# Pool engine's start condition for clearing the compression buffers that reuse the x-staging area

A Trainium2 kernel in raw Bass, reviewed for correctness before it was run.

## The reference

~~~python
import jax
import jax.numpy as jnp
from jax import lax
import numpy as np
D_MODEL = 1024
BATCH = 1
SEQ = 1024
DEPTH = 1
DEC_BATCH = 8
DEC_SEQ = 8
PAST_LEN = 1024
PAGE_SIZE = 128
HEAD_DIM = 64
NSA_HEADS = 8
NSA_KV_HEADS = 2
NSA_GROUP = NSA_HEADS // NSA_KV_HEADS
NSA_W = NSA_HEADS * HEAD_DIM
NSA_KV_W = NSA_KV_HEADS * HEAD_DIM
CMP_LEN = 32
CMP_STRIDE = 16
CMP_HID = 128
SLC_BLOCK = 64
SLC_TOPK = 16
WINDOW = 512
RET_HEADS = 4
RET_W = RET_HEADS * HEAD_DIM
RET_CHUNK = 64
MEM_HEADS = 4
MEM_W = MEM_HEADS * HEAD_DIM
N_MEM = 256
MIX_W = NSA_W + RET_W + MEM_W
IN_SIZES = (NSA_W, 2 * NSA_KV_W, 2 * NSA_KV_W, 2 * NSA_KV_W, 3 * NSA_HEADS, NSA_W, RET_W, RET_W, RET_W, RET_W, MEM_W, MEM_W)
IN_W = 2 * NSA_W + 6 * NSA_KV_W + 3 * NSA_HEADS + 4 * RET_W + 2 * MEM_W
Q_BLOCK = 128
ROPE_BASE = 10000.0
EPS = 1e-6
NEG_INF = -1e30
SCALE = HEAD_DIM ** -0.5
kernel_name = 'hymba_nsa_retention_decoder_step'
def rmsnorm(x, g):
    xf = x.astype(jnp.float32)
    y = xf * lax.rsqrt(jnp.mean(xf * xf, axis=-1, keepdims=True) + EPS)
    return (y * g.astype(jnp.float32)).astype(x.dtype)
def masked_softmax(s, mask):
    s = jnp.where(mask, s.astype(jnp.float32), NEG_INF)
    m = jnp.max(s, axis=-1, keepdims=True)
    e = jnp.where(mask, jnp.exp(s - m), 0.0)
    return e / jnp.maximum(jnp.sum(e, axis=-1, keepdims=True), 1e-30)
def rope(x, pos):
    half = HEAD_DIM // 2
    inv = ROPE_BASE ** (-jnp.arange(half, dtype=jnp.float32) / half)
    ang = pos.astype(jnp.float32)[:, None] * inv[None, :]
    cos = jnp.cos(ang)[None, :, None, :]
    sin = jnp.sin(ang)[None, :, None, :]
    xf = x.astype(jnp.float32)
    x1, x2 = xf[..., :half], xf[..., half:]
    return jnp.concatenate([x1 * cos - x2 * sin, x1 * sin + x2 * cos], axis=-1).astype(x.dtype)
def split_cols(h):
    cuts = np.cumsum(np.array(IN_SIZES))[:-1].tolist()
    return jnp.split(h, cuts, axis=-1)
def mixer_inputs(x, ln_g, w_in):
    B, T = x.shape[:2]
    h = rmsnorm(x, ln_g) @ w_in
    q_n, kv_c, kv_s, kv_w, g_n, z_n, q_r, k_r, v_r, z_r, q_m, z_m = split_cols(h)
    kvs = lambda a: a.reshape(B, T, 2, NSA_KV_HEADS, HEAD_DIM)
    heads = lambda a, n: a.reshape(B, T, n, HEAD_DIM)
    gates = jax.nn.sigmoid(g_n.astype(jnp.float32)).reshape(B, T, 3, NSA_KV_HEADS, NSA_GROUP, 1)
    return (heads(q_n, NSA_HEADS), kvs(kv_c), kvs(kv_s), kvs(kv_w), gates, z_n,
            heads(q_r, RET_HEADS), heads(k_r, RET_HEADS), heads(v_r, RET_HEADS), z_r,
            heads(q_m, MEM_HEADS), z_m)
def nsa_compress(kv, comp):
    pe, w1, b1, w2 = comp
    B, L = kv.shape[:2]
    nch = L // CMP_STRIDE
    ch = kv[:, :nch * CMP_STRIDE].reshape(B, nch, CMP_STRIDE, 2, NSA_KV_HEADS, HEAD_DIM)
    pe_r = pe.reshape(2, 2, CMP_STRIDE, HEAD_DIM)
    w1_r = w1.reshape(2, 2, CMP_STRIDE, HEAD_DIM, CMP_HID)
    pe_lo = pe_r[:, 0].transpose(1, 0, 2)[:, :, None, :]
    pe_hi = pe_r[:, 1].transpose(1, 0, 2)[:, :, None, :]
    lo = jnp.einsum('bcpvkd,vpdh->bcvkh', ch[:, :-1] + pe_lo, w1_r[:, 0])
    hi = jnp.einsum('bcpvkd,vpdh->bcvkh', ch[:, 1:] + pe_hi, w1_r[:, 1])
    h = jax.nn.gelu(lo + hi + b1[None, None, :, None, :])
    return jnp.einsum('bcvkh,vhd->bcvkd', h, w2)
def nsa_cmp_attend(q, t, kc, vc):
    nc = kc.shape[1]
    end = jnp.arange(nc) * CMP_STRIDE + CMP_LEN - 1
    s = jnp.einsum('bqkgd,bckd->bkgqc', q, kc) * SCALE
    p = masked_softmax(s, end[None, :] <= t[:, None])
    o = jnp.einsum('bkgqc,bckd->bqkgd', p.astype(vc.dtype), vc)
    return o, p.sum(axis=2)
def slc_importance(imp, nb):
    r = SLC_BLOCK // CMP_STRIDE
    need = r * nb + 1
    lead = [(0, 0)] * (imp.ndim - 1)
    pp = jnp.pad(imp, lead + [(1, 0)])
    cur = pp.shape[-1]
    if cur >= need:
        pp = pp[..., :need]
    else:
        pp = jnp.pad(pp, lead + [(0, need - cur)])
    return pp[..., :r * nb].reshape(pp.shape[:-1] + (nb, r)).sum(-1) + pp[..., r::r]
def gathered_attend(qb, kg, vg, mask):
    s = jnp.einsum('bqkgd,bkqsd->bkgqs', qb, kg) * SCALE
    p = masked_softmax(s, mask[:, :, None])
    return jnp.einsum('bkgqs,bkqsd->bqkgd', p.astype(vg.dtype), vg)
def window_attend(qb, t, kw, vw, kpos):
    s = jnp.einsum('bqkgd,bskd->bkgqs', qb, kw) * SCALE
    mask = (kpos[None, :] <= t[:, None]) & (kpos[None, :] > t[:, None] - WINDOW) & (kpos[None, :] >= 0)
    p = masked_softmax(s, mask)
    return jnp.einsum('bkgqs,bskd->bqkgd', p.astype(vw.dtype), vw)
def nsa_prompt(q, kv_c, kv_s, kv_w, gates, comp):
    B, T = q.shape[:2]
    nb = T // SLC_BLOCK
    k_top = min(SLC_TOPK, nb)
    kvc = nsa_compress(kv_c, comp)
    kc, vc = kvc[:, :, 0], kvc[:, :, 1]
    sel = kv_s.reshape(B, nb, SLC_BLOCK, 2, NSA_KV_HEADS, HEAD_DIM).transpose(3, 0, 4, 1, 2, 5)
    ks, vs = sel[0], sel[1]
    kw = jnp.pad(kv_w, ((0, 0), (WINDOW, 0), (0, 0), (0, 0), (0, 0)))
    qg = q.reshape(B, T, NSA_KV_HEADS, NSA_GROUP, HEAD_DIM)
    blk = jnp.arange(nb)
    bi = jnp.arange(B)[:, None, None]
    hi = jnp.arange(NSA_KV_HEADS)[None, :, None]
    def query_block(q0):
        qb = lax.dynamic_slice_in_dim(qg, q0, Q_BLOCK, axis=1)
        gb = lax.dynamic_slice_in_dim(gates, q0, Q_BLOCK, axis=1)
        t = q0 + jnp.arange(Q_BLOCK)
        o_c, imp = nsa_cmp_attend(qb, t, kc, vc)
        score = slc_importance(imp, nb)
        cur = (t // SLC_BLOCK)[:, None]
        forced = (blk[None, :] == 0) | (blk[None, :] == cur) | (blk[None, :] == cur - 1)
        valid = blk[None, :] * SLC_BLOCK <= t[:, None]
        score = jnp.where(forced, jnp.inf, jnp.where(valid, score, -jnp.inf))
        top_s, idx = lax.top_k(score, k_top)
        flat = idx.reshape(B, NSA_KV_HEADS, Q_BLOCK * k_top)
        kg = ks[bi, hi, flat].reshape(B, NSA_KV_HEADS, Q_BLOCK, k_top * SLC_BLOCK, HEAD_DIM)
        vg = vs[bi, hi, flat].reshape(B, NSA_KV_HEADS, Q_BLOCK, k_top * SLC_BLOCK, HEAD_DIM)
        kpos = (idx[..., None] * SLC_BLOCK + jnp.arange(SLC_BLOCK)).reshape(B, NSA_KV_HEADS, Q_BLOCK, k_top * SLC_BLOCK)
        ok = jnp.broadcast_to((top_s > -jnp.inf)[..., None], idx.shape + (SLC_BLOCK,)).reshape(kpos.shape)
        o_s = gathered_attend(qb, kg, vg, (kpos <= t[None, None, :, None]) & ok)
        wb = lax.dynamic_slice_in_dim(kw, q0, WINDOW + Q_BLOCK, axis=1)
        kpos_w = q0 - WINDOW + jnp.arange(WINDOW + Q_BLOCK)
        o_w = window_attend(qb, t, wb[:, :, 0], wb[:, :, 1], kpos_w)
        return gb[:, :, 0] * o_c + gb[:, :, 1] * o_s + gb[:, :, 2] * o_w
    o = lax.map(query_block, jnp.arange(0, T, Q_BLOCK))
    return o.transpose(1, 0, 2, 3, 4, 5).reshape(B, T, NSA_W)
def nsa_sample(q, kv_c, kv_s, kv_w, gates, comp, pool_cmp, pool_slc, win_buf, page_table):
    DB, S = q.shape[:2]
    t = PAST_LEN + jnp.arange(S)
    qg = q.reshape(DB, S, NSA_KV_HEADS, NSA_GROUP, HEAD_DIM)
    past_c = pool_cmp[page_table].reshape(DB, PAST_LEN, 2, NSA_KV_HEADS, HEAD_DIM)
    kvc = nsa_compress(jnp.concatenate([past_c, kv_c], axis=1), comp)
    o_c, imp = nsa_cmp_attend(qg, t, kvc[:, :, 0], kvc[:, :, 1])
    nbp = PAST_LEN // SLC_BLOCK
    score = slc_importance(imp, nbp)
    blk = jnp.arange(nbp)
    score = jnp.where((blk == 0) | (blk == nbp - 1), jnp.inf, score)
    k_top = min(SLC_TOPK - 1, nbp)
    _, idx = lax.top_k(score, k_top)
    bpp = PAGE_SIZE // SLC_BLOCK
    phys = page_table[jnp.arange(DB)[:, None, None, None], idx // bpp]
    rows = (idx % bpp)[..., None] * SLC_BLOCK + jnp.arange(SLC_BLOCK)
    hidx = jnp.arange(NSA_KV_HEADS)[None, :, None, None, None]
    g = pool_slc[phys[..., None], rows, :, hidx]
    nk = k_top * SLC_BLOCK
    kg = g[..., 0, :].reshape(DB, NSA_KV_HEADS, S, nk, HEAD_DIM)
    vg = g[..., 1, :].reshape(DB, NSA_KV_HEADS, S, nk, HEAD_DIM)
    k_new, v_new = kv_s[:, :, 0], kv_s[:, :, 1]
    s_past = jnp.einsum('bqkgd,bkqsd->bkgqs', qg, kg)
    s_new = jnp.einsum('bqkgd,bjkd->bkgqj', qg, k_new)
    s = jnp.concatenate([s_past, s_new], axis=-1) * SCALE
    causal = jnp.arange(S)[None, :] <= jnp.arange(S)[:, None]
    mask = jnp.concatenate([jnp.ones((S, nk), dtype=bool), causal], axis=-1)
    p = masked_softmax(s, mask)
    o_s = (jnp.einsum('bkgqs,bkqsd->bqkgd', p[..., :nk].astype(vg.dtype), vg)
           + jnp.einsum('bkgqj,bjkd->bqkgd', p[..., nk:].astype(v_new.dtype), v_new))
    buf = jnp.concatenate([win_buf, kv_w], axis=1)
    wb = win_buf.shape[1]
    kpos_w = PAST_LEN - wb + jnp.arange(wb + S)
    o_w = window_attend(qg, t, buf[:, :, 0], buf[:, :, 1], kpos_w)
    o = gates[:, :, 0] * o_c + gates[:, :, 1] * o_s + gates[:, :, 2] * o_w
    return o.reshape(DB, S, NSA_W), buf[:, S:]
def ret_log_decay():
    return jnp.log1p(-jnp.exp2(-5.0 - jnp.arange(RET_HEADS, dtype=jnp.float32)))
def retention_chunk(state, q, k, v, log_g):
    C = q.shape[1]
    n = jnp.arange(C, dtype=jnp.float32)
    diff = n[:, None] - n[None, :]
    dmat = jnp.where(diff >= 0, jnp.exp(log_g[:, None, None] * jnp.maximum(diff, 0.0)), 0.0)
    q = q * SCALE
    s = jnp.einsum('bnhd,bmhd->bhnm', q, k) * dmat[None]
    inner = jnp.einsum('bhnm,bmhe->bnhe', s, v)
    xi = jnp.exp(log_g[None, :] * (n[:, None] + 1.0))
    cross = jnp.einsum('bnhd,bhde->bnhe', q * xi[None, :, :, None], state)
    zeta = jnp.exp(log_g[None, :] * (C - 1.0 - n[:, None]))
    new_state = (jnp.exp(log_g * C)[None, :, None, None] * state
                 + jnp.einsum('bmhd,bmhe->bhde', k * zeta[None, :, :, None], v))
    return inner + cross, new_state
def head_groupnorm(o, g):
    mu = jnp.mean(o, axis=-1, keepdims=True)
    var = jnp.mean(jnp.square(o - mu), axis=-1, keepdims=True)
    y = (o - mu) * lax.rsqrt(var + EPS)
    return y.reshape(o.shape[:2] + (RET_W,)) * g.astype(jnp.float32)
def retention_prompt(q, k, v, pos, gn):
    B, T = q.shape[:2]
    q, k = rope(q, pos), rope(k, pos)
    log_g = ret_log_decay()
    nch = T // RET_CHUNK
    to_chunks = lambda a: a.astype(jnp.float32).reshape(B, nch, RET_CHUNK, RET_HEADS, HEAD_DIM).transpose(1, 0, 2, 3, 4)
    def step(st, qkv):
        o, st = retention_chunk(st, qkv[0], qkv[1], qkv[2], log_g)
        return st, o
    st0 = jnp.zeros((B, RET_HEADS, HEAD_DIM, HEAD_DIM), jnp.float32)
    st, o = lax.scan(step, st0, (to_chunks(q), to_chunks(k), to_chunks(v)))
    o = o.transpose(1, 0, 2, 3, 4).reshape(B, T, RET_HEADS, HEAD_DIM)
    return head_groupnorm(o, gn), st
def retention_sample(q, k, v, pos, state, gn):
    q, k = rope(q, pos), rope(k, pos)
    o, st = retention_chunk(state.astype(jnp.float32), q.astype(jnp.float32), k.astype(jnp.float32),
                            v.astype(jnp.float32), ret_log_decay())
    return head_groupnorm(o, gn), st
def mem_kv(mem, g, w):
    B = mem.shape[0]
    return (rmsnorm(mem, g) @ w).reshape(B, N_MEM, 2, MEM_HEADS, HEAD_DIM)
def mem_attend(q, mkv):
    s = jnp.einsum('bqhd,bmhd->bhqm', q, mkv[:, :, 0]) * SCALE
    p = jax.nn.softmax(s.astype(jnp.float32), axis=-1)
    return jnp.einsum('bhqm,bmhd->bqhd', p.astype(mkv.dtype), mkv[:, :, 1])
def finish(x, o_n, z_n, o_r, z_r, o_m, z_m, w_out):
    B, T = x.shape[:2]
    f32 = jnp.float32
    mix = jnp.concatenate([
        o_n.astype(f32) * jax.nn.silu(z_n.astype(f32)),
        o_r.astype(f32) * jax.nn.silu(z_r.astype(f32)),
        o_m.reshape(B, T, MEM_W).astype(f32) * jax.nn.silu(z_m.astype(f32)),
    ], axis=-1).astype(x.dtype)
    return x + mix @ w_out
def setup_inputs(seed: int = 0) -> dict:
    key = jax.random.key(seed)
    ks = jax.random.split(key, 24)
    f32 = jnp.float32
    nrm = lambda k, s, sc: jax.random.normal(k, s, f32) * sc
    n_pages = PAST_LEN // PAGE_SIZE
    n_used = DEC_BATCH * n_pages
    n_pool = n_used + n_used // 4
    wb = min(WINDOW, PAST_LEN)
    page_table = jax.random.permutation(ks[8], n_pool)[:n_used].reshape(DEC_BATCH, n_pages).astype(jnp.int32)
    return {
        'x_prompt': nrm(ks[0], (BATCH, SEQ, D_MODEL), 1.0),
        'mem_prompt': nrm(ks[1], (BATCH, N_MEM, D_MODEL), 1.0),
        'x_sample': nrm(ks[2], (DEC_BATCH, DEC_SEQ, D_MODEL), 1.0),
        'cache_nsa_cmp': nrm(ks[3], (DEPTH, n_pool, PAGE_SIZE, 2, NSA_KV_HEADS, HEAD_DIM), 1.0),
        'cache_nsa_slc': nrm(ks[4], (DEPTH, n_pool, PAGE_SIZE, 2, NSA_KV_HEADS, HEAD_DIM), 1.0),
        'cache_nsa_win': nrm(ks[5], (DEPTH, DEC_BATCH, wb, 2, NSA_KV_HEADS, HEAD_DIM), 1.0),
        'state_ret': nrm(ks[6], (DEPTH, DEC_BATCH, RET_HEADS, HEAD_DIM, HEAD_DIM), 1.0),
        'cache_mem': nrm(ks[7], (DEPTH, DEC_BATCH, N_MEM, 2, MEM_HEADS, HEAD_DIM), 1.0),
        'page_table': page_table,
        'ln_mix': 1.0 + nrm(ks[9], (DEPTH, D_MODEL), 0.05),
        'w_in': nrm(ks[10], (DEPTH, D_MODEL, IN_W), D_MODEL ** -0.5),
        'cmp_pe': nrm(ks[11], (DEPTH, 2, CMP_LEN, HEAD_DIM), 0.1),
        'cmp_w1': nrm(ks[12], (DEPTH, 2, CMP_LEN * HEAD_DIM, CMP_HID), (CMP_LEN * HEAD_DIM) ** -0.5),
        'cmp_b1': nrm(ks[13], (DEPTH, 2, CMP_HID), 0.02),
        'cmp_w2': nrm(ks[14], (DEPTH, 2, CMP_HID, HEAD_DIM), CMP_HID ** -0.5),
        'ret_gn': 1.0 + nrm(ks[15], (DEPTH, RET_W), 0.05),
        'ln_mem': 1.0 + nrm(ks[16], (DEPTH, D_MODEL), 0.05),
        'w_mem_kv': nrm(ks[17], (DEPTH, D_MODEL, 2 * MEM_W), D_MODEL ** -0.5),
        'w_out': nrm(ks[18], (DEPTH, MIX_W, D_MODEL), MIX_W ** -0.5),
        'ln_final': 1.0 + nrm(ks[19], (D_MODEL,), 0.05),
    }
def reference(x_prompt, mem_prompt, x_sample, cache_nsa_cmp, cache_nsa_slc, cache_nsa_win, state_ret, cache_mem,
              page_table, ln_mix, w_in, cmp_pe, cmp_w1, cmp_b1, cmp_w2, ret_gn, ln_mem, w_mem_kv, w_out, ln_final):
    xp, xs = x_prompt, x_sample
    T = xp.shape[1]
    S = xs.shape[1]
    pos_p = jnp.arange(T)
    pos_s = PAST_LEN + jnp.arange(S)
    cmp_p, cmp_s, slc_p, slc_s, win_p, win_s, ret_p, ret_s, mem_p = [], [], [], [], [], [], [], [], []
    for l in range(DEPTH):
        comp = (cmp_pe[l], cmp_w1[l], cmp_b1[l], cmp_w2[l])
        q_n, kv_c, kv_s, kv_w, g_n, z_n, q_r, k_r, v_r, z_r, q_m, z_m = mixer_inputs(xp, ln_mix[l], w_in[l])
        o_n = nsa_prompt(q_n, kv_c, kv_s, kv_w, g_n, comp)
        o_r, st_r = retention_prompt(q_r, k_r, v_r, pos_p, ret_gn[l])
        mkv = mem_kv(mem_prompt, ln_mem[l], w_mem_kv[l])
        o_m = mem_attend(q_m, mkv)
        xp = finish(xp, o_n, z_n, o_r, z_r, o_m, z_m, w_out[l])
        cmp_p.append(kv_c)
        slc_p.append(kv_s)
        win_p.append(kv_w[:, T - min(WINDOW, T):])
        ret_p.append(st_r)
        mem_p.append(mkv)
        q_n, kv_c, kv_s, kv_w, g_n, z_n, q_r, k_r, v_r, z_r, q_m, z_m = mixer_inputs(xs, ln_mix[l], w_in[l])
        o_n, new_win = nsa_sample(q_n, kv_c, kv_s, kv_w, g_n, comp, cache_nsa_cmp[l], cache_nsa_slc[l],
                                  cache_nsa_win[l], page_table)
        o_r, st_r = retention_sample(q_r, k_r, v_r, pos_s, state_ret[l], ret_gn[l])
        o_m = mem_attend(q_m, cache_mem[l])
        xs = finish(xs, o_n, z_n, o_r, z_r, o_m, z_m, w_out[l])
        cmp_s.append(kv_c)
        slc_s.append(kv_s)
        win_s.append(new_win)
        ret_s.append(st_r)
    y_prompt = rmsnorm(xp, ln_final)
    y_sample = rmsnorm(xs, ln_final)
    return (y_prompt, y_sample, jnp.stack(cmp_p), jnp.stack(cmp_s), jnp.stack(slc_p), jnp.stack(slc_s),
            jnp.stack(win_p), jnp.stack(win_s), jnp.stack(ret_p), jnp.stack(ret_s), jnp.stack(mem_p))
_drawn_inputs = setup_inputs
def setup_inputs(seed=0):
    import zlib
    import numpy as np
    out = dict(_drawn_inputs(seed))
    spreads = {}
    factors = {'cache_nsa_cmp': 2.764,
     'cache_nsa_slc': 4.878,
     'cmp_pe': 5.637,
     'cmp_b1': 8.0,
     'ret_gn': 4.299,
     'cache_mem': 3.24}
    for name, (base, spread) in spreads.items():
        noise = np.random.default_rng([zlib.crc32(name.encode()), seed]).standard_normal(out[name].shape)
        drawn = base * np.exp(spread * noise) if base else spread * noise
        out[name] = jnp.asarray(drawn.astype(out[name].dtype))
    for name, factor in factors.items():
        out[name] = (out[name] * factor).astype(out[name].dtype)
    return out
~~~

## The kernel before

This version failed with a data race:

~~~text
RaceCondition: Single-core race (core 0)
WRITE(c_cthi_75) without proper synchronization with prior op READ(a_xs0_72) which is PE instruction #441, but this WRITE is only synchronized with PE instructions through #440.
Prior Instruction I-3894 :  PE Matmult wait:S[x_lo]>=17 out=[dt.float32@psum_set+2048:[[4096, 128], [1, 128]]] in=[dt.float32@f_ident_51_set:[[128, 128], [1, 128]], dt.float32@a_xs0_72_set:[[1024, 128], [1, 128]]] start_tensor_calc=True stop_tensor_calc=True is_transpose=True tile_size=(128, 128) tile_position=(0, 0) 
Current Instruction I-16685 :  PL Memset out=[dt.float32@c_cthi_75_set+256:[[2080, 128], [260, 8], [1, 4]]] mode=Const constant=0  update:S[c_zero]++1
~~~

Parts that the change does not touch are left out, as marked.

~~~python
import numpy as np
import concourse.bass as bass
from concourse import mybir
F32 = mybir.dt.float32
F32R = mybir.dt.float32r
BF16 = mybir.dt.bfloat16
I32 = mybir.dt.int32
ALU = mybir.AluOpType
ACT = mybir.ActivationFunctionType
AX = mybir.AxisListType
D = 1024
T = 1024
NDB, DS = 8, 8
NS_TOK = NDB * DS
PAST, PAGE, NPOOL = 1024, 128, 80
NPG = PAST // PAGE
HD = 64
QT = T // 128
NT = QT + 1
NM = 256
WIN = 512
INW = 3352
KT = D // 128
SCALE = HD ** -0.5
EPS = 1e-6
NEG = -1e30
C_QN, C_KVC, C_KVS, C_KVW, C_G, C_ZN, C_QR, C_ZR, C_QM, C_ZM = 0, 512, 768, 1024, 1280, 1304, 1816, 2584, 2840, 3096
CHUNKS = [(0, 512, 256), (0, 768, 256), (0, 1816, 256), (0, 2072, 256), (0, 2328, 256), (0, 1024, 280), (1, 0, 256), (1, 256, 256),
          (0, 0, 256), (0, 256, 256), (0, 2840, 256), (0, 1304, 256), (0, 1560, 256), (0, 2584, 256), (0, 3096, 256)]
NCH = len(CHUNKS)
LOG_G = np.log1p(-np.exp2(-5.0 - np.arange(4)))
# ... lines 32 to 35 left out
def constants():
# ... lines 37 to 53 left out
    pos = np.concatenate([np.arange(T), np.tile(PAST + np.arange(DS), NDB)])
    n = np.concatenate([np.arange(T) % 128, np.tile(np.arange(DS), NDB)]) + 1
# ... lines 56 to 71 left out
    blk = np.tile(np.arange(14, dtype=f)[None, :] + 1, (128, 1))
    c["c_blk"] = blk
    return c
M_CAUSAL, M_TAIL, M_CMP, M_NEW, M_WINH = 0, 128, 256, 256 + 64 * QT, 256 + 64 * QT + 256
M_W = M_WINH + 8
# ... lines 77 to 95 left out
def build(nc, io):
    BASE = (nc.sbuf_base + 63) // 64 * 64
    LIMIT = nc.sbuf_usable_end
    sem = {}
    def S(name):
        if name not in sem:
            sem[name] = nc.alloc_semaphore(name)
        return sem[name]
    hD = nc.dram_tensor("h_scratch", [T + NS_TOK, INW], F32, kind="Internal").ap()
    oD = nc.dram_tensor("o_scratch", [NDB * 64, 3 * HD], F32, kind="Internal").ap()
    omD = nc.dram_tensor("om_scratch", [NDB * 32, HD], F32, kind="Internal").ap()
    mD = nc.dram_tensor("mix_scratch", [T + NS_TOK, D], F32, kind="Internal").ap()
# ... lines 108 to 115 left out
    NCOL = T + NS_TOK + 2 * 128
# ... lines 117 to 123 left out
    VC = fix("VC", [64, NDB + 1, 128])
    KCp = fix("KCp", [128, 2, 64], F32R)
    OC = fix("OC", [128, NT, 256])
# ... lines 127 to 129 left out
    WMAX = 280
    HST = 4
# ... lines 132 to 141 left out
    psum = nc.alloc_psum_tensor("psum", [128, 8 * 512], F32)
    bank = lambda b, n=512: psum[:, 512 * b:512 * b + n]
    CTW = 260
# ... lines 145 to 156 left out
    G = rc("G", [128, 16, 2, HD])
# ... lines 158 to 162 left out
    RT = [rg(f"RT{i}", [128, 4, 128]) for i in range(2)]
    AT = [rg(f"AT{i}", [128, 2, 2, 128]) for i in range(2)]
    ro = [rg(f"ro{i}", [128, 512]) for i in range(2)]
    rtmp = rg("rtmp", [128, 4, 8, 32])
    BD = rg("BD", [128, 2, 128])
    kvt = rg("kvt", [128, 4, 128])
    rsq = rg("rsq", [128, 256])
    QZ = rg("QZ", [128, 2, NDB, NS_TOK])
    KZ = rg("KZ", [NS_TOK, NDB, 256])
# ... lines 172 to 182 left out
    NNB = 6
    NPT = 3
    rp = Region(nc, arena, "p_")
    split_at = rp.at
    QA = [rp(f"QA{i}", [128, 12, 128], F32R) for i in range(2)]
    QB = [rp(f"QB{i}", [128, 12, 128], F32R) for i in range(2)]
    P = [rp(f"P{i}", [128, T]) for i in range(2)]
# ... lines 190 to 205 left out
    KS = rp("KS", [128, 2, 2, T], F32R)
    v_at = rp.at
    V = rp("V", [128, 2, QT, 128])
    KM = rp("KM", [128, 4, NM], F32R)
    VM = rp("VM", [128, 2, 256])
# ... lines 211 to 218 left out
    SG = ru("SG", [128, 2, NPG, 256])
    MK = nc.alloc_sbuf_tensor_at("s_MK", [128, 4, 2, 512], F32, offset=sg_at)
    WG = ru("WG", [128, 2, 4, 256])
# ... lines 222 to 226 left out
    QP = ru("QP", [128, NDB, 64])
    QM = ru("QM", [128, 2, NDB, 32])
    PC = ru("PC", [128, 64])
    pw_at = ru.at
    PW = ru("PW", [128, WIN + 64])
    PM = nc.alloc_sbuf_tensor_at("s_PM", [128, NM], F32, offset=pw_at)
# ... lines 233 to 236 left out
    PTS = ru("PTS", [128, 15, 128])
# ... lines 238 to 241 left out
    PTM = ru("PTM", [128, 2, 128])
# ... lines 243 to 273 left out
    NITEM = NDB // 2 + 1
    NIDX = 2 * NITEM
    item = lambda idx: (idx % NITEM, idx // NITEM)
    irows = lambda u: 128 if u < NDB // 2 else 64
    ACT_CHUNKS = (5, 11, 12, 13, 14)
    MEM_CHUNKS = (6, 7)
# ... lines 280 to 299 left out
            if n >= 2:
                job(0, n - 2)
            if n >= 3:
                job(1, n - 3)
        steps.append(("x_end", 0))
        steps.append(("regroup", 0))
        steps.append(("gather", 1))
        steps.append(("split", ("w", 2)))
        evict(0)
        job(1, NT - 1)
        groups = []
        for idx in range(NIDX):
            u, v = item(idx)
            groups.append(([("split", ("c", 1))] if idx == NITEM else []) + [("tr", 2 * idx)] + ([("pe", v)] if u == 0 else []))
            groups.append([("tr", 2 * idx + 1)] + ([("regroup", idx + 1)] if idx + 1 < NIDX else [("load_rc", 0)]) + ([("gather", idx + 2)] if idx + 2 < NIDX else []))
            groups.append(([("sec", idx - 1)] if idx else []) + [("hid", 2 * idx)])
            groups.append([("hid", 2 * idx + 1), ("gelu", idx)])
        groups += [[], [("sec", NIDX - 1)], [("r_init", 0), ("rope", 0)], [("rope", 1)], [], [("r_t", 0)], [("r_s", 0)]]
        for n in range(NT):
            groups.append([("r_t", n + 1)] if n + 1 < NT else [("r_z", 0)])
            groups.append([("r_o", n)] + ([("load_r", n + 2), ("rope", n + 2)] if n + 2 < NT else [("r_bd_out", 0)] if n == QT - 1 else [("r_s_out", 0)]))
            groups.append([("r_s", n + 1)] if n + 1 < NT else [("r_fin", 0), ("load_k", 0)])
            groups += [[], []]
        groups += [[], [], [("ktr", 0), ("ktr", 1)], [("ktr", 2), ("ktr", 3)], [("ktr", 4), ("maskb", 0)]]
        total = 0
        for j in range(2, NCH):
            tiles = (NT, NT + 1) if j in MEM_CHUNKS else range(NT)
            for i, t in enumerate(tiles):
                if j + 1 < NCH and i == (0 if j in MEM_CHUNKS else 2):
                    steps.append(("split", ("w", j + 1)))
                job(j, t)
                evict(2)
                if groups:
                    steps.extend(groups.pop(0))
        evict(0)
        assert not groups, len(groups)
        return jobs, steps
    proj_jobs, b_steps = trunk()
    ring = [e for what, e in b_steps if what == "split"]
    ring_at = {e: 2 * k for k, e in enumerate(ring)}
    def by_act(j):
        return j in ACT_CHUNKS
    def evac_count(q, act):
        return sum(by_act(j) == act for j, _ in proj_jobs[:q + 1])
    def wait_evac(eng, q):
        act = by_act(proj_jobs[q][0])
        eng.wait_ge(S("h_evac_act") if act else S("h_evac_dve"), evac_count(q, act))
    last_job, first_job = {}, {}
    for q, (j, t) in enumerate(proj_jobs):
        last_job[j] = q
        first_job.setdefault(j, q)
    def wait_stored(eng, q):
        for i in range(HST):
            eng.wait_ge(S(f"h_out{i}"), 16 * len(range(i, q + 1, HST)))
    def load_raw(sp, m):
        if m >= 2 * len(ring):
            return
        (kind, j), half = ring[m // 2], m % 2
        if m >= 2:
            sp.wait_ge(S("w_split"), m - 1)
        if kind == "w":
            n = w_n[j]
            sp.dma_start(wraw[half][:, 0:4 * n].rearrange("p (k n) -> p k n", k=4), w_src[j][:, 4 * half:4 * half + 4, :]).then_inc(S(f"w_in{half}"), 16)
        else:
            sp.dma_start(wraw[half][:, 0:1024].rearrange("p (k h) -> p k h", k=8),
                         io["cmp_w1"][0, j].rearrange("(l k q) h -> q l k h", l=2, k=8)[:, half]).then_inc(S(f"w_in{half}"), 16)
    def split_views(e, half):
        kind, j = e
        if kind == "w":
            n, ks = w_n[j], slice(4 * half, 4 * half + 4)
            return wraw[half][:, 0:4 * n].rearrange("p (k n) -> p k n", k=4), whi[j % 2][:, ks, 0:n], wlo[j % 2][:, ks, 0:n]
        return wraw[half][:, 0:1024].rearrange("p (k h) -> p k h", k=8), w1hi[:, half], w1lo[:, half]
    def split_hi(act, e):
        for half in range(2):
            m = ring_at[e] + half
            act.wait_ge(S(f"w_in{half}"), 16 * (m // 2 + 1))
            if half == 0 and e[0] == "w" and e[1] >= 2:
                act.wait_ge(S("h_mm"), last_job[e[1] - 2] + 1)
            if half == 0 and e == ("c", 1):
                act.wait_ge(S("c_mm"), NITEM)
            raw, hi, _ = split_views(e, half)
            nc.scalar.copy(hi, raw).then_inc(S("w_hi"), 1)
    def split_lo(dve, e):
        for half in range(2):
            dve.wait_ge(S("w_hi"), ring_at[e] + half + 1)
            raw, hi, lo = split_views(e, half)
            nc.vector.tensor_tensor(lo, raw, hi.bitcast(F32), ALU.subtract).then_inc(S("w_split"), 1)
    def mm3(out, jw, k, n, col, rows, first, last):
        hi, lo = xhi[:, k, col:col + rows], xlo[:, k, col:col + rows]
        wh, wl = whi[jw][:, k, 0:n], wlo[jw][:, k, 0:n]
        nc.tensor.matmul(out, hi, wh, start=first, stop=False)
        nc.tensor.matmul(out, hi, wl, start=False, stop=False)
        return nc.tensor.matmul(out, lo, wh, start=False, stop=last)
    def job_out(q):
        j, t = proj_jobs[q]
        return psum[0:tile_rows(t), 512 * (q % 4):512 * (q % 4) + w_n[j]]
    def x_src(n, g):
        return bank(4 + (2 * n + g) % 4).rearrange("p (k c) -> p k c", k=4)[:, :, 0:tile_rows(n)]
    def x_split(n, g, dst):
        return dst[:, 4 * g:4 * g + 4, tile_col(n):tile_col(n) + tile_rows(n)]
    def sp_trunk(sp):
        n_gather = [0]
        def load_x(n):
            if n >= 2:
                sp.wait_ge(S("x_scaled"), n - 1)
            sp.dma_start(xraw[n % 2][0:tile_rows(n), :], x_rows[n]).then_inc(S(f"x_in{n % 2}"), 16)
        for dst, src in ((ident[:], io["c_ident"]), (colc[:], io["c_col"]), (pt[:], io["page_table"].rearrange("b p -> (b p)").rearrange("(a n) -> a n", a=1)),
                         (gb[:, 0, :], io["ln_mix"].to_broadcast([128, D])), (gb[:, 1, :], io["ln_mem"].to_broadcast([128, D]))):
            sp.dma_start(dst, src).then_inc(S("const_in"), 16)
        load_raw(sp, 0)
        load_raw(sp, 1)
        load_x(0)
        load_x(1)
        for what, n in b_steps:
            if what == "x" and n + 2 < NT + 2:
                load_x(n + 2)
            elif what == "split":
                load_raw(sp, ring_at[n] + 2)
                load_raw(sp, ring_at[n] + 3)
            elif what == "x_end":
                sp.wait_ge(S("x_scaled"), NT + 2)
                sp.dma_start(pe_raw[:], io["cmp_pe"][0].rearrange("v (l q) d -> (v l) (q d)", q=2)).then_inc(S("c_const"), 16)
                for v in range(2):
                    sp.dma_start(b1[:, v:v + 1], io["cmp_b1"][0, v].rearrange("(h o) -> h o", o=1)).then_inc(S("c_const"), 16)
                sp.dma_start(w2[:], io["cmp_w2"][0].rearrange("v h d -> h v d")).then_inc(S("c_const"), 16)
                sp.dma_start(io["new_win_s"][0, :, 0:WIN - DS].rearrange("b t a k d -> b t (a k d)"),
                             io["cache_nsa_win"][0, :, DS:WIN].rearrange("b t a k d -> b t (a k d)")).then_inc(S("out_done"), 16)
            elif what == "gather":
                u, v = item(n)
                if n >= 1:
                    sp.wait_ge(S("c_regroup"), 2 * n)
                if u < NDB // 2:
                    for j in range(2 * NPG):
                        page = sp.value_load(pt[0:1, 2 * NPG * u + j:2 * NPG * u + j + 1], min_val=0, max_val=NPOOL - 1)
                        sp.dma_start(G[8 * j:8 * j + 8].rearrange("c p k d -> c p (k d)"),
                                     io["cache_nsa_cmp"][0, bass.ds(page, 1), :, v].rearrange("o (c p) k d -> (o c) p (k d)", p=16)).then_inc(S("g_in"), 16)
                else:
                    wait_stored(sp, last_job[0])
                    sp.dma_start(G[0:64].rearrange("c p k d -> c p (k d)"),
                                 hD[0:T, C_KVC + 128 * v:C_KVC + 128 * v + 128].rearrange("(c p) n -> c p n", p=16)).then_inc(S("g_in"), 16)
            elif what == "load_rc":
                sp.wait_ge(S("c_regroup"), 2 * NIDX)
                sp.dma_start(retc[:], io["c_ret"]).then_inc(S("r_const"), 16)
                sp.dma_start(gnb[:], io["ret_gn"].to_broadcast([128, 256])).then_inc(S("r_const"), 16)
                wait_stored(sp, last_job[4])
                load_r(sp, 0)
                sp.wait_ge(S("c_tr"), 4 * NIDX)
                load_r(sp, 1)
            elif what == "load_r":
                load_r(sp, n)
                if n == 2:
                    sp.wait_ge(S("r_zero"), 2)
                    for i in range(4):
                        pr, par = i // 2, i % 2
                        q = slice(64 * par, 64 * par + 64)
                        sp.dma_start(BDs[q, :, pr, q], io["state_ret"][0, :, 2 * pr + par].rearrange("b d e -> d b e")).then_inc(S("r_state"), 16)
            elif what == "r_bd_out":
                sp.wait_ge(S("r_bd"), QT)
                for par in range(2):
                    q = slice(64 * par, 64 * par + 64)
                    sp.dma_start(io["new_ret_p"][0, 0, par::2].rearrange("h d e -> d h e"), BD[q, :, q]).then_inc(S("r_stout"), 16)
            elif what == "r_s_out":
                sp.wait_ge(S("r_ns"), 4)
                for i in range(4):
                    pr, par = i // 2, i % 2
                    q = slice(64 * par, 64 * par + 64)
                    sp.dma_start(io["new_ret_s"][0, :, 2 * pr + par].rearrange("b d e -> d b e"), BDs[q, :, pr, q]).then_inc(S("r_stout"), 16)
            elif what == "load_k":
                sp.wait_ge(S("r_done"), NT)
                sp.wait_ge(S("r_use"), NT)
                sp.wait_ge(S("r_stout"), 16 * 6)
                wait_stored(sp, last_job[10])
                for br, c in enumerate((C_KVS, C_KVW)):
                    sp.dma_start(Ktok[:, br], hD[0:T, c:c + 128].rearrange("(t p) n -> p t n", p=128)).then_inc(S("p_const"), 16)
                sp.dma_start(Kmt[:], new_mem[:, 0:256].rearrange("(t p) n -> p t n", p=128)).then_inc(S("p_const"), 16)
                sp.dma_start(mraw[:], io["c_mask"]).then_inc(S("p_const"), 16)
                load_q(sp, 0)
                for br, c in enumerate((C_KVS, C_KVW)):
                    sp.dma_start(V[:, br], hD[0:T, c + 128:c + 256].rearrange("(t p) n -> p t n", p=128)).then_inc(S("p_v"), 16)
                sp.dma_start(VM[:], new_mem[:, 256:512].rearrange("(t p) n -> p t n", p=128)).then_inc(S("p_v"), 16)
    def load_r(sp, n):
        if n >= 2:
            sp.wait_ge(S("r_use"), n - 1)
            sp.wait_ge(S("r_rope"), n - 1)
        r = tile_rows(n)
        sp.dma_start(rr[n % 2][0:r], hD[128 * n:128 * n + r, C_QR:C_QR + 768]).then_inc(S(f"r_in{n % 2}"), 16)
        sp.dma_start(rt[n % 2][0:r], io["c_rope"][128 * n:128 * n + r, :]).then_inc(S(f"r_in{n % 2}"), 16)
    def load_q(sp, i):
        rows = slice(128 * i, 128 * i + 128)
        if i == 1:
            sp.wait_ge(S("p_maskb"), 1)
        if i >= 2:
            sp.wait_ge(S("p_tr"), q_last[i - 2] + 1)
        for j in range(2):
            sp.dma_start(qd[i % 2][:, 0:8, j, :], hD[rows, 0:512].rearrange("p (h d) -> p h d", d=HD)).then_inc(S(f"p_q{i % 2}"), 16)
            sp.dma_start(qd[i % 2][:, 8:12, j, :], hD[rows, C_QM:C_QM + 256].rearrange("p (h d) -> p h d", d=HD)).then_inc(S(f"p_q{i % 2}"), 16)
    def pool_trunk(pool):
        ch = Link(pool, S("r_pool"))
        for what, n in b_steps:
            if what == "x_end":
                pool.wait_ge(S("x_scaled"), NT + 2)
                for h in range(2):
                    pool.memset(hid[h][:], 0.0).then_inc(S("c_zero"), 1)
                pool.memset(cthi[:, :, 256:CTW].bitcast(F32), 0.0).then_inc(S("c_zero"), 1)
                pool.memset(ctlo[:, :, 256:CTW].bitcast(F32), 0.0).then_inc(S("c_zero"), 1)
            elif what == "ev":
                j, t = proj_jobs[n]
                r, w = tile_rows(t), w_n[j]
                wait_evac(pool, n)
                c = CHUNKS[j][1]
                dst = new_mem[128 * (t - NT):128 * (t - NT) + 128, c:c + w] if j in MEM_CHUNKS else hD[128 * t:128 * t + r, c:c + w]
                pool.dma_start(dst, hst[n % HST][0:r, 0:w]).then_inc(S(f"h_out{n % HST}"), 16)
            elif what == "regroup":
                u, v = item(n)
                r = irows(u)
                pool.wait_ge(S("g_in"), 16 * sum(2 * NPG if item(k)[0] < NDB // 2 else 1 for k in range(n + 1)))
                if n == 0:
                    pool.wait_ge(S("x_ms"), NT + 2)
                else:
                    pool.wait_ge(S("c_tr"), 4 * n)
                for k in range(2):
                    pool.tensor_copy(G2[0:r, k], G[0:r, :, k, :]).then_inc(S("c_regroup"), 1)
            elif what == "r_init":
                pool.wait_ge(S("c_l2"), NIDX)
            elif what == "rope":
                rope(pool, ch, n)
                if n == 1:
                    pool.memset(BDs[:], 0.0).then_inc(S("r_zero"), 1)
                    pool.memset(QZ[:], 0.0).then_inc(S("r_zero"), 1)
            elif what == "r_z":
                pool.wait_ge(S("r_rt"), NT)
                pool.wait_ge(S("r_zero"), 2)
                for pr in range(2):
                    for b in range(NDB):
                        i = pool.tensor_copy(QZ[:, pr, b, DS * b:DS * b + DS], RT[QT % 2][:, pr, DS * b:DS * b + DS])
                i.then_inc(S("r_qz"), 1)
                pool.wait_ge(S("r_rope"), NT)
                for b in range(NDB):
                    i = pool.tensor_scalar(KZ[:, b], ro[QT % 2][0:NS_TOK, 256:512], colc[0:NS_TOK, 10 + b:11 + b], None, ALU.mult)
                i.then_inc(S("r_qz"), 1)
    def rope(pool, ch, n):
        r = tile_rows(n)
        pool.wait_ge(S(f"r_in{n % 2}"), 32 * (n // 2 + 1))
        if n >= 2:
            pool.wait_ge(S("r_use"), n - 1)
        v = rr[n % 2][0:r, 0:512].rearrange("p (h t e) -> p h t e", h=8, t=2)
        o = ro[n % 2][0:r].rearrange("p (h t e) -> p h t e", h=8, t=2)
        cs = rt[n % 2][0:r, 0:256].rearrange("p (h e) -> p h e", h=8)
        sn = rt[n % 2][0:r, 256:512].rearrange("p (h e) -> p h e", h=8)
        if n >= 1:
            pool.wait_ge(S("r_rope"), n)
        for i, (x, w) in enumerate(((0, cs), (1, sn), (0, sn), (1, cs))):
            ch.do(pool.tensor_tensor(rtmp[0:r, i], v[:, :, x], w, ALU.mult))
        ch.wait()
        ch.do(pool.tensor_tensor(o[:, :, 0], rtmp[0:r, 0], rtmp[0:r, 1], ALU.subtract))
        pool.tensor_tensor(o[:, :, 1], rtmp[0:r, 2], rtmp[0:r, 3], ALU.add).then_inc(S("r_rope"), 1)
    def pe_trunk(pe):
        def project(q):
            j, t = proj_jobs[q]
            if q == first_job[j]:
                pe.wait_ge(S("w_split"), ring_at["w", j] + 2)
            if j == 0 or (j in MEM_CHUNKS and q == first_job[j]):
                pe.wait_ge(S("x_lo"), 2 * (NT + 2 if j else t + 1))
            if q >= 4:
                wait_evac(pe, q - 4)
            for k in range(KT):
                l = mm3(job_out(q), j % 2, k, w_n[j], tile_col(t), tile_rows(t), k == 0, k == KT - 1)
            l.then_inc(S("h_mm"), 1)
        def regions(m):
            idx = m // 2
            r = irows(item(idx)[0])
            pe.wait_ge(S("c_regroup"), 2 * idx + 2)
            for g in range(2 * (m % 2), 2 * (m % 2) + 2):
                c = 4 * idx + g
                pe.wait_ge(S("c_lo"), c - 1) if c >= 2 else pe.wait_ge(S("x_lo"), 2 * (NT + 2))
                for j in range(4):
                    kk, kv = 2 * g + j // 2, j % 2
                    l = nc.tensor.transpose(bank(4 + c % 2)[:, 128 * j:128 * j + r], G2[0:r, kv, 2 * kk:2 * kk + 2, :], ident[0:r, 0:r])
                l.then_inc(S("c_tr"), 1)
        def hidden(m):
            idx, l = m // 2, m % 2
            u, v = item(idx)
            n = 2 * irows(u) + (2 if u == 0 else 0)
            if l == 0:
                if u == 0:
                    pe.wait_ge(S("w_split"), ring_at["c", v] + 2)
                    pe.wait_ge(S("c_pel"), v + 1)
                if idx == 0:
                    pe.wait_ge(S("c_zero"), 4)
                pe.wait_ge(S("c_lo"), 4 * idx + 4)
                if idx >= 1:
                    pe.wait_ge(S("c_gelu"), idx)
            out = bank(6, n)
            for kk in range(8):
                wh, wl = w1hi[:, l, kk], w1lo[:, l, kk]
                first, last = l == 0 and kk == 0, l == 1 and kk == 7
                nc.tensor.matmul(out, wh, cthi[:, kk, l:l + n], start=first, stop=False)
                nc.tensor.matmul(out, wh, ctlo[:, kk, l:l + n], start=False, stop=False)
                i = nc.tensor.matmul(out, wl, cthi[:, kk, l:l + n], start=False, stop=last)
            if l == 1:
                i.then_inc(S("c_mm"), 1)
        def second(idx):
            u, v = item(idx)
            pe.wait_ge(S("c_gelu"), idx + 1)
            if idx:
                pe.wait_ge(S("c_kv"), kv_count(idx - 1))
            else:
                pe.wait_ge(S("c_const"), 64)
            h = hid[idx % 2]
            nb = 2 if u < NDB // 2 else 1
            for kv in range(2):
                if v == 0:
                    i = nc.tensor.matmul(psum[64 * kv:64 * kv + 64, 512 * 7:512 * 7 + 64 * nb], w2[:, 0], h[:, nb * kv:nb * kv + nb], start=True, stop=True)
                else:
                    for b in range(nb):
                        o = 512 * 7 + 128 * b + 64 * kv
                        i = nc.tensor.matmul(psum[0:64, o:o + 64], h[:, nb * kv + b], w2[:, 1], start=True, stop=True)
            i.then_inc(S("c_l2"), 1)
        pe.wait_ge(S("const_in"), 80)
        for what, n in b_steps:
            if what == "x":
                r = tile_rows(n)
                pe.wait_ge(S("x_scaled"), n + 1)
                for g in range(2):
                    i = 2 * n + g
                    if i >= 4:
                        pe.wait_ge(S("x_lo"), i - 3)
                    for k in range(4):
                        l = nc.tensor.transpose(bank(4 + i % 4)[:, 128 * k:128 * k + r], xs[n % 2][0:r, 128 * (4 * g + k):128 * (4 * g + k) + 128], ident[0:r, 0:r])
                    l.then_inc(S("x_tr"), 1)
            elif what == "job":
                project(n)
            elif what == "tr":
                regions(n)
            elif what == "pe":
                pe.wait_ge(S("c_const"), 64)
                pe.wait_ge(S("x_lo"), 2 * (NT + 2))
                nc.tensor.transpose(psum[:, 512 * 7 + 448:512 * 7 + 480], pe_raw[:], ident[0:32, 0:32]).then_inc(S("c_pe"), 1)
            elif what == "hid":
                hidden(n)
            elif what == "sec":
                second(n)
            elif what == "r_t":
                r_transposes(pe, n)
            elif what == "r_s":
                r_scores(pe, n)
            elif what == "r_o":
                r_output(pe, n)
            elif what == "ktr":
                pe.wait_ge(S("p_const"), 64)
                pe.wait_ge(S("r_done"), NT)
                if n == 4:
                    pe.wait_ge(S("p_klo"), 2)
                    for pr in range(2):
                        for m in range(2):
                            l = nc.tensor.transpose(bank(4)[:, 256 * pr + 128 * m:256 * pr + 128 * m + 128], Kmt[:, m, 128 * pr:128 * pr + 128], ident[:])
                else:
                    for j in range(4):
                        l = nc.tensor.transpose(bank(4 + n)[:, 128 * j:128 * j + 128], Ktok[:, n // 2, 4 * (n % 2) + j, :], ident[:])
                l.then_inc(S("p_ktr"), 1)
    def kv_count(idx):
        return idx + 1 + (idx >= NITEM - 1)
    def ct_views(idx, g, dst):
        r = irows(item(idx)[0])
        return (dst[:, 2 * g:2 * g + 2, 0:2 * r].rearrange("p k (v c) -> p k v c", v=2),
                bank(4 + g % 2).rearrange("p (k v c) -> p k v c", k=2, v=2)[:, :, :, 0:r])
    def pe_views(v, dst):
        return dst[:, :, 256:258], psum[:, 512 * 7 + 448 + 16 * v:512 * 7 + 464 + 16 * v].rearrange("p (l k) -> p k l", l=2)
    def k_views(n, kv):
        if n < 4:
            rows, ks = slice(64 * kv, 64 * kv + 64), slice(512 * (n % 2), 512 * (n % 2) + 512)
            other = slice(64 - 64 * kv, 128 - 64 * kv)
            return KS[rows, n // 2, kv, ks], KS[other, n // 2, kv, ks], psum[rows, 512 * (4 + n):512 * (4 + n) + 512]
        rows, other = slice(64 * kv, 64 * kv + 64), slice(64 - 64 * kv, 128 - 64 * kv)
        return KM[rows, kv::2, :], KM[other, kv::2, :], psum[rows, 2048:2560].rearrange("p (h m) -> p h m", h=2)
    def act_trunk(act):
        def hi(n):
            for g in range(2):
                act.wait_ge(S("x_tr"), 2 * n + g + 1)
                nc.scalar.copy(x_split(n, g, xhi), x_src(n, g)).then_inc(S("x_hi"), 1)
        for what, n in b_steps:
            if what == "x":
                r = tile_rows(n)
                act.wait_ge(S(f"x_in{n % 2}"), 16 * (n // 2 + 1))
                nc.scalar.activation(xsq[0:r, :], xraw[n % 2][0:r, :], ACT.Square, accum_out=small[0:r, n:n + 1]).then_inc(S("x_ss"), 1)
                act.wait_ge(S("x_ms"), n + 1)
                nc.scalar.activation(small[0:r, 32 + n:33 + n], small[0:r, 16 + n:17 + n], ACT.Sqrt).then_inc(S("x_sd"), 1)
                if n >= 1:
                    hi(n - 1)
            elif what == "x_end":
                hi(NT + 1)
            elif what == "split":
                split_hi(act, n)
            elif what == "ev" and by_act(proj_jobs[n][0]):
                j, t = proj_jobs[n]
                act.wait_ge(S("h_mm"), n + 1)
                if n >= HST:
                    act.wait_ge(S(f"h_out{n % HST}"), 16 * (n // HST))
                src, dst = job_out(n), hst[n % HST][0:tile_rows(t)]
                if j == 5:
                    nc.scalar.copy(dst[:, 0:256], src[:, 0:256]).then_inc(S("h_part"), 1)
# ... lines 701 to 703 left out
            elif what == "tr":
                idx = n // 2
                if n % 2 == 0:
                    act.wait_ge(S("c_mm"), idx) if idx else act.wait_ge(S("x_scaled"), NT + 2)
                for g in range(2 * (n % 2), 2 * (n % 2) + 2):
                    act.wait_ge(S("c_tr"), 4 * idx + g + 1)
# ... lines 710 to 748 left out
    def dve_trunk(dve):
# ... lines 750 to 772 left out
        for what, n in b_steps:
            if what == "x":
# ... lines 775 to 780 left out
                if n >= 2:
                    dve.wait_ge(S("x_tr"), 2 * (n - 1))
                nc.vector.scalar_tensor_tensor(out=xs[n % 2][0:r, :], in0=xraw[n % 2][0:r, :], scalar=small[0:r, 48 + n:49 + n],
                                               in1=gb[0:r, int(n >= NT), :], op0=ALU.mult, op1=ALU.mult).then_inc(S("x_scaled"), 1)
                if n >= 1:
                    lo(n - 1)
# ... lines 787 to 833 left out
    KV_BANKS = (5, 6, 4, 5)
# ... lines 835 to 970 left out
    UN = 18
    SM = 28
    GROUPS = (0, 7, 15, 22, SM)
    NG = len(GROUPS) - 1
    NV = UN * QT
    NPAIR = NDB // 2
    T_NEWS, T_NEWW, T_CMP = 12, 13, 14
    S_CHUNKS = [[(0, 128), (1, 128), (2, 128), (3, 128)], [(4, 128), (5, 128), (6, 128), (7, 128)],
                [(8, 128), (9, 128), (10, 128), (11, 128)], [(T_NEWS, 64), (T_NEWW, 64), (T_CMP, 64)]]
    D_ORDER = [QT] + list(range(QT))
# ... lines 981 to 1710 left out
_OUTS = [("y_prompt", (1, T, D)), ("y_sample", (NDB, DS, D)),
# ... lines 1712 to 1716 left out
def kernel(**inputs):
# ... lines 1718 to 1721 left out
    for name, a in {**inputs, **constants()}.items():
        a = np.ascontiguousarray(a)
        arrays[f"in_{name}"] = a
        io[name] = nc.dram_tensor(f"in_{name}", a.shape, mybir.dt.from_np(a.dtype), kind="ExternalInput").ap()
    for name, shape in _OUTS:
        io[name] = nc.dram_tensor(f"out_{name}", shape, F32, kind="ExternalOutput").ap()
# ... lines 1728 to 1731 left out
~~~

## The change

The compression stage places `cthi`, `ctlo` and `hid` in arena space that earlier held the x staging tiles (`xraw`, `xs`, `gb`). Pool zeroes `hid` and the padding columns of `cthi` and `ctlo` once that space is free. The edit makes Pool wait for the last PE transpose of x, through `x_tr`, where it used to wait for the last DVE scaling, through `x_scaled`. PE is the last reader of `xs`, so the clears then follow every use of the old tiles.

~~~diff
--- before.py
+++ after.py
@@ -496,9 +496,9 @@
     def pool_trunk(pool):
         ch = Link(pool, S("r_pool"))
         for what, n in b_steps:
             if what == "x_end":
-                pool.wait_ge(S("x_scaled"), NT + 2)
+                pool.wait_ge(S("x_tr"), 2 * (NT + 2))
                 for h in range(2):
                     pool.memset(hid[h][:], 0.0).then_inc(S("c_zero"), 1)
                 pool.memset(cthi[:, :, 256:CTW].bitcast(F32), 0.0).then_inc(S("c_zero"), 1)
                 pool.memset(ctlo[:, :, 256:CTW].bitcast(F32), 0.0).then_inc(S("c_zero"), 1)
~~~

## The check

The check is the build for the chip, then a run in the instruction-level simulator with its race detector on. The run must end, and the outputs must be finite and agree with the reference within bounds. The ways it can end:

A. it passes
B. a data race: two accesses to the same memory (SBUF, PSUM or DRAM) that nothing orders, a PSUM bank conflict among them
C. a semaphore race: a wait that different increments can meet, or an increment or clear that is not ordered with a wait and can change what the wait sees
D. deadlock or hang: instructions wait on each other for ever, whether the build finds the cycle, the simulator stops, or the run times out
E. NaN or inf turns up in an output or on the way
F. wrong values: finite, but they differ from the reference by more than the check allows
G. a read of memory that was never written or still holds another tile's data, or an access out of bounds
H. the build refuses the kernel: no space, an operand or instruction that the hardware rules do not allow, or a check of the builder such as low-precision accumulation
I. the chip stops the program with an error

## The review, before the run

**The reported conflict.** `xs[n % 2]` is written by DVE (`x_scaled`) and read by the PE transposes (`x_tr`). `x_scaled >= NT + 2` therefore proves the last write of `xs`, not the last read.

The numbers fit the report. Before tile 10, PE issues 10·8 = 80 transposes. It also issues jobs (0,0..7) and (1,0..6), which are 15·24 = 360 matmuls. That makes 440, so #441 is tile 10's first transpose, reading `xs0` columns 0:128.

`cthi` takes 8·260·4 = 8320 bytes per partition. If it starts where two 4096-byte `xraw` tiles start, its last 16 zeroed bytes, 8304 to 8320, fall inside the first 512 bytes of `xs0`. This layout is inferred, but it explains why exactly that instruction was named.

**The new wait.** PE runs `l.then_inc(S("x_tr"), 1)` once per group of four, two groups per tile, over NT + 2 = 11 tiles. That is 22 increments, equal to `2 * (NT + 2)`. ACT's `hi(NT + 1)` already waits for the same final value, so it is reachable. Only PE increments `x_tr`, on the last matmul of each group, and matmuls complete in order. Value 22 covers #448 and with it all reads of `xs0` and `xs1`.

**What the old wait covered.** PE waits `x_scaled >= n + 1` before each tile, so `x_tr >= 22` implies `x_scaled >= 11`. DVE's reads of `xraw` are then finished. ACT's Square writes to `xsq` are ordered through the `x_ms`/`x_sd` chain ahead of the scaling. The detector credited Pool with PE work only reachable through evacuations, so it follows transitive order. `ctlo`, if next at 8320 to 16640, spans `xs0`, `xs1` and the start of `gb`; all are covered.

**Deadlock.** Every engine walks the same `b_steps`.
- Tile 10's transposes need `x_lo >= 17` and `18`, which is tile 8's `lo`, run by DVE in step x 9.
- They also need `x_scaled >= 11`, for which DVE waits `x_tr >= 18`.
- PE's preceding job q = 14 needs evacuation 10, whose store slot needs Pool DMAs issued before `x_end`.
- Nothing before the last x transpose needs `c_zero`; `hidden` does, later. No cycle.

**Other writers over the old tiles.**
- ACT's first `tr` still waits `x_scaled`, but then waits `c_tr >= 1`. PE raises that after the x transposes, so `cthi[.., 0:256]` is safe.
- DVE's low parts should follow ACT's high parts and so inherit that order.
- `regroup` 0 waits `g_in` and `x_ms`, but follows the clears in Pool's program and inherits `x_tr`.
- SP at `x_end` still waits `x_scaled` before loading `pe_raw`, `b1` and `w2`. With `cthi` and `ctlo` first in the region, these start at 16640 or later, past `xs1` at 16384, and meet only `gb`. That wait suffices on this layout.

**Clears against consumers.** There are four `c_zero` increments, and `hidden` waits for 4 before its first matmul. The gelu write to `hid` follows `c_mm`, hence `c_zero`. The ACT writes to columns 0:256 are disjoint from the cleared 256:260. The widest read is l + n = 1 + 258 = 259, below 260.

**Values and build.** The clears write the same zeros, and no shape, dtype or allocation changes. Pool starts only slightly later.

**Least trust.** The writes of the positional columns `dst[:, :, 256:258]` must wait for Pool's clears; those ACT and DVE lines are not shown. SP's `x_end` loads rest on an inferred layout. The earlier run stopped at this conflict, so the retention and attention phases of this version have no result yet. The visible handovers there look complete: `r_stout` expects 6 DMAs, two from `r_bd_out` and four from `r_s_out`; `r_init` waits all `c_l2`; `load_k` waits `r_done` and `r_use`.

Chances: A 0.74, B 0.14, C 0.02, D 0.02, E 0.01, F 0.04, G 0.01, H 0.01, I 0.01.

Forecast: A

## The result

The version failed with a data race.

~~~text
PsumBankConflict: PSUM bank conflict (core 0): PE WRITE(psum) and the earlier DVE READ(psum) both use PSUM bank 7, partitions 0-31, and nothing orders them: the earlier instruction is DVE instruction #173 and engine PE is only synchronized with DVE instructions through #172. Two engines may not access one 2048-byte PSUM bank within the same 32-partition quadrant at the same time, reads included and whether or not their bytes overlap (here partitions 0-127 on DVE and 0-127 on PE): the bank is one single-ported RAM per partition and the hardware does not arbitrate. On trn2 the NEFF runs to completion and NRT reports TRAINIUM_NC_ERROR_TYPE_PSUM_COLLISION (NRT_EXEC_COMPLETED_WITH_ERR, code 1004), a colliding read can return corrupted data and a colliding Activation or DVE write is mostly dropped; measured for every pairing of a PE write, an Activation read or write and a DVE read or write in one block, clean across quadrants and across banks. Order the two with a semaphore wait, or put them on different banks. (neuron-cc's scheduler fences such pairs, in a pass concourse does not run; Tile serializes the accesses to each PSUM bank.)
Prior Instruction I-13843 : DVE TensorCopy wait:S[c_l2]>=4 out=[dt.float32@f_KCs_54_set+384:[[512, 128], [1, 128]]] in=[dt.float32@psum_set+3584:[[4096, 128], [1, 128]]]  update:S[c_kv]++1
Current Instruction I-4901 :  PE Matmult wait:S[x_lo]>=22 out=[dt.float32@psum_set+4032:[[4096, 128], [1, 32]]] in=[dt.float32@f_ident_51_set:[[128, 32], [1, 32]], dt.float32@c_pe_raw_80_set:[[128, 32], [1, 128]]] start_tensor_calc=True stop_tensor_calc=True is_transpose=True tile_size=(32, 128) tile_position=(0, 0)  update:S[c_pe]++1
~~~

## The repair

A later version passed the same check. Against the failing version:

~~~diff
--- before.py
+++ after.py
@@ -597,18 +597,20 @@
                 nc.tensor.matmul(out, wh, ctlo[:, kk, l:l + n], start=False, stop=False)
                 i = nc.tensor.matmul(out, wl, cthi[:, kk, l:l + n], start=False, stop=last)
             if l == 1:
                 i.then_inc(S("c_mm"), 1)
         def second(idx):
             u, v = item(idx)
             pe.wait_ge(S("c_gelu"), idx + 1)
             if idx:
                 pe.wait_ge(S("c_kv"), kv_count(idx - 1))
+                if idx == NITEM - 1:
+                    pe.wait_ge(S("c_pel"), 2)
             else:
                 pe.wait_ge(S("c_const"), 64)
             h = hid[idx % 2]
             nb = 2 if u < NDB // 2 else 1
             for kv in range(2):
                 if v == 0:
                     i = nc.tensor.matmul(psum[64 * kv:64 * kv + 64, 512 * 7:512 * 7 + 64 * nb], w2[:, 0], h[:, nb * kv:nb * kv + nb], start=True, stop=True)
                 else:
                     for b in range(nb):
@@ -627,19 +629,19 @@
                     for k in range(4):
                         l = nc.tensor.transpose(bank(4 + i % 4)[:, 128 * k:128 * k + r], xs[n % 2][0:r, 128 * (4 * g + k):128 * (4 * g + k) + 128], ident[0:r, 0:r])
                     l.then_inc(S("x_tr"), 1)
             elif what == "job":
                 project(n)
             elif what == "tr":
                 regions(n)
             elif what == "pe":
                 pe.wait_ge(S("c_const"), 64)
-                pe.wait_ge(S("x_lo"), 2 * (NT + 2))
+                pe.wait_ge(S("c_kv"), kv_count(NITEM - 2)) if n else pe.wait_ge(S("x_lo"), 2 * (NT + 2))
                 nc.tensor.transpose(psum[:, 512 * 7 + 448:512 * 7 + 480], pe_raw[:], ident[0:32, 0:32]).then_inc(S("c_pe"), 1)
             elif what == "hid":
                 hidden(n)
             elif what == "sec":
                 second(n)
             elif what == "r_t":
                 r_transposes(pe, n)
             elif what == "r_s":
                 r_scores(pe, n)
~~~

## Which parts matter

Each of these was run through the same check:

- only the part of the repair at lines 606 to 606 (from `else:`) of the failing version: failed with a data race, as before
- only the part of the repair at lines 636 to 636 (from `pe.wait_ge(S("x_lo"), 2 * (NT + 2))`) of the failing version: failed with a data race ("PsumBankConflict: PSUM bank conflict (core 0): PE WRITE(psum) and the earlier Activation READ(psum) both use PSUM bank 7, partitions 0-31, and nothing orders them: the earlier instruction is Activation instruction #89 and engine PE is only synchronized with Activation instructions through #88. Two engines may not access one 2048-byte PSUM bank within the same 32-partition quadrant at the same time, reads included and whether or not their bytes overlap (here partitions 0-127 on Activation and 0-63 on PE): the bank is one single-ported RAM per partition an")

## Why

**The fault.** PSUM bank 7 carries two streams in the compression stage, and around idx 5 PE does not order one against the other.

- `second(idx)` writes the layer-two result at columns 0:128 (up to 0:256 when `v` is 1), for example `psum[64 * kv:64 * kv + 64, 512 * 7:512 * 7 + 64 * nb]`. DVE copies it out and raises `c_kv`.
- The `pe` step transposes `pe_raw` into `psum[:, 512 * 7 + 448:512 * 7 + 480]`.

The columns are disjoint, but the bank and the quadrants are the same. The `pe` step waits only `c_const` and `pe.wait_ge(S("x_lo"), 2 * (NT + 2))`. That covers the x transposes that used bank 7 earlier. It covers nothing that DVE reads from the bank later.

**The trip.** `NITEM` is 5, so `pe` runs at idx 0 and idx 5. The DVE copy waits `c_l2>=4` and writes `KCs+384`, which is 3·128. It is therefore the evacuation of `second(3)`.

One group is popped per projection from j = 2 on, nine tiles per chunk for j = 2 to 5:

- Group 18, after job 36, is `sec 3`, `hid 8`.
- Group 19, after job 37, is `hid 9`, `gelu 4`.
- Group 20, after job 38, is `split ("c", 1)`, `tr 10`, `pe 1`.
- Group 22, after job 40, is `sec 4`, `hid 10`.

Between `sec 3` and `pe 1`, PE waits on DVE for `c_lo` up to 20, which is `tr 9`, before `sec 3`. It also waits for the evacuation of job 34, through `wait_evac(pe, q - 4)` at job 38. If `evict(2)` keeps two jobs pending, DVE makes that evacuation just before the `sec 3` copy. This fits "#173" against "through #172". The wait that would cover the copy, `kv_count(3)` = 4 in `second(4)`, comes two groups after `pe 1`.

At idx 0 there is no fault, because no layer-two result exists yet.

**The change.** The Pool wait on `x_tr` has nothing to do with this conflict. The bank-7 lines are untouched by it. The `cthi`/`xs0` report is gone, and the later version passed without altering that wait.

**The repair.** Its two parts close two different orders.

- At `pe 1`, `pe.wait_ge(S("c_kv"), kv_count(NITEM - 2))` waits for 4, so the `second(3)` copy is done before the transpose writes. The old `x_lo` wait remains at n = 0, and PE's own order carries it to `pe 1`.
- In `second(4)`, `pe.wait_ge(S("c_pel"), 2)` makes PE wait until the transposed `pe` columns have been consumed. `hidden(10)` already waits `c_pel` for 2, but `sec 4` stands before `hid 10` in group 22. On the first pass `hidden(0)` precedes `second(0)`, so that case was covered.

The runs of parts bear this out. The `second` part alone fails as before. The `pe` part alone removes the DVE conflict and exposes an Activation read against a PE write on partitions 0-63. That shape fits the kv = 0 matmul of `second(4)` against the read of `pe 1`'s columns. The conflict report does not print the instructions, so this match rests on order and shape. Both parts are needed.

They are real orderings through existing semaphores, and so a cure. Neither locked in the passing run: the fourth `c_kv` follows the earlier `second(3)`, and the second `c_pel` follows the earlier `pe 1`.

**Not settled.** The exact DVE and Activation instructions around the two reads lie in lines left out, so the step from #172 to #173 and from #88 to #89 is inferred. Moving the `pe` columns to a bank that no layer-two result uses might also serve (not run).

## On a chip

If the two accesses overlapped in time, yes: by the Trainium skill's page on PSUM, two engines in one bank and quadrant raise `PSUM_COLLISION` even at disjoint columns, the run ends with status 1004, and the DVE read can return wrong data. By the step order PE issues about 104 matmuls and transposes between `second(3)` and the `pe 1` transpose, so DVE would have to run late; no run here shows whether it does.

## The review in hindsight

The review was right about the edit itself: the count of 22 on `x_tr`, the placing of #441 and the ordering of `xs` hold up. It forecast A and gave B 0.14.

The step that fell short, true as far as it goes, is: "The earlier run stopped at this conflict, so the retention and attention phases of this version have no result yet." The old report came from the clear at `x_end`, and all PE steps of the compression stage follow that in the step list. Those steps therefore had no result to lean on either. The review audited that stage for SBUF overlap ("Other writers over the old tiles"), for the clears and `c_zero`, and for deadlock. It listed no users of any PSUM bank.

A list of the compression stage's PE writes to bank 7 could be made from the PE code alone. `second` writes `512 * 7` and guards itself with `c_kv`. The `pe` step writes `512 * 7 + 448` and waits only `c_const` and `x_lo`. `("pe", v)` is added whenever `u == 0`, hence again at idx 5, after `sec 3` and before the `c_kv` wait in `second(4)`.

Reading the order inside `([("sec", idx - 1)] if idx else []) + [("hid", 2 * idx)]` would have shown the second hole too: `second(4)` runs before the `c_pel` wait in `hidden(10)`.

## What to carry to other kernels

When a race report is fixed, treat everything after the reported point as untested, the rest of the same stage included. For each PSUM bank, list every writer and reader by bank and quadrant, since disjoint columns still conflict. Where a step recurs on a later pass, check its waits against what the bank holds then; a wait that suffices on the first pass may already be met on the second. Check both directions: the new write after the old read, and the next write after the new read.
